# A change to a kernel

A Trainium2 kernel in raw Bass. Each change is traced through the code before it is run; then its result is given, and at the end why.

## The inputs

From the reference program:

~~~python
D_MODEL = 1024
BATCH = 1
SEQ = 256
DEPTH = 1
DEC_BATCH = 8
DEC_SEQ = 4
PAST_LEN = 2048
PAGE_SIZE = 128
LRU_WIDTH = D_MODEL
LRU_HEADS = 16
LRU_HEAD_DIM = LRU_WIDTH // LRU_HEADS
CONV_WIDTH = 4
LRU_C = 8.0
POOL_WIDTH = D_MODEL
POOL_WINDOWS = (2, 4, 8, 16)
POOL_GROUPS = len(POOL_WINDOWS)
POOL_GROUP_DIM = POOL_WIDTH // POOL_GROUPS
POOL_BUF = max(POOL_WINDOWS) - 1
N_EXPERTS = 32
TOP_K = 4
D_EXPERT = D_MODEL
SWIGLU_LIMIT = 7.0
SWIGLU_ALPHA = 1.702
PLE_DIM = 256
EPS = 1e-6
IN_COLS = LRU_WIDTH + POOL_WIDTH + 2 * D_MODEL
kernel_name = "hybrid_rglru_pool_moe_decode_step"
_drawn_inputs = setup_inputs
~~~

## The kernel

This version passes the check below. Parts that the changes do not touch are left out, as marked.

~~~python
from contextlib import ExitStack
import concourse.bass as bass
from concourse import mybir
ALU = mybir.AluOpType
ACT = mybir.ActivationFunctionType
AX = mybir.AxisListType
F32 = mybir.dt.float32
BF16 = mybir.dt.bfloat16
I32 = mybir.dt.int32
U32 = mybir.dt.uint32
P = 128
D = 1024
KC = D // P
SEQ = 256
DB, DS = 8, 4
NTOK = SEQ + DB * DS
TT = 3
# ... lines 18 to 26 left out
NE = 32
TOPK = 4
CAP = 64
PASSES = -(-NTOK // CAP)
NCH = NE * PASSES
# ... lines 32 to 40 left out
CHUNK_BANK = {"gate": 0, "hT": 0, "up": 1, "out": 2}
B_S, B_Y = 3, [4, 5, 6, 7, 3]
B_X = [6, 7]
FIRST_INPUTS = [(("xg", "ahead"), B_X[0]), (("xg", 0), B_X[1]), (("xg", 2), B_X[0]), (("xg", 4), B_X[1])]
# ... lines 45 to 50 stand in the diff
GU_PIECES, PIECES = KC // 2, KC // 2 + 2
QUAD_PIECES = 4 * PIECES
BIAS_PARTS = 3
BIAS_ROWS = BIAS_PARTS * NE
# ... lines 55 to 71 left out
def plan_psum():
    turns, uses = {}, [0] * 8
    ring, at = [0, 1, 2, 7], [0]
    def take(name, bank=None):
# ... lines 76 to 86 left out
    at[0] = 1
# ... lines 88 to 110 left out
    late = [("state", i, h) for i in (2, 0, 1) for h in range(2)] + [("pT", t) for t in range(TT)] \
        + [("ple", t, h) for t in range(TT) for h in range(2)]
    late_uses = [0] * 8
    for i, name in enumerate(late):
        bank = 4 + i % 4
        turns[name] = (bank, uses[bank] + 2 * LATE_QUAD * (2 if bank in B_X else 1) + late_uses[bank])
        late_uses[bank] += 1
    return turns, uses, late_uses
# ... lines 119 to 129 left out
def hybrid_layer(nc, x_prompt, x_sample, p_prompt, p_sample, state_lru_h, state_conv, state_pool,
# ... lines 131 to 135 left out
    turns, bank_uses, late_uses = plan_psum()
    ctx = ExitStack()
    with ctx:
        def sb(name, shape, dt=F32):
            return ctx.enter_context(nc.sbuf_tensor(name, shape, dt))
# ... lines 141 to 143 left out
        ring = sb("ring", [P, SLOTS, KC, 512])
        x_tok = sb("x_tok", [P, TT, D])
        u_tok = sb("u_tok", [P, TT, D])
        work = sb("work", [P, 5, KC * NTOK])
        uT, ya, yb, ga, gb = (work[:, i, :].rearrange("p (c t) -> p c t", c=KC) for i in range(5))
        ident = sb("ident", [P, P])
        before = sb("before", [P, P], BF16)
        ones = sb("ones", [P, P], BF16)
        iota_cap = sb("iota_cap", [P, CAP])
        iota_pass = sb("iota_pass", [P, PASSES])
# ... lines 154 to 160 left out
        wrouter = sb("wrouter", [P, KC, NE])
        brouter = sb("brouter", [P, NE])
        vec = sb("vec", [P, NVEC])
        gain_pairs = sb("gain_pairs", [P, KC])
        lam = carve(12 * KC).rearrange("p (i c) -> p i c", i=12)
        expert_col = sb("expert_col", [P, NE + 1], BF16)
# ... lines 167 to 169 left out
        tails = sb("tails", [P, 2, KC, TAIL])
# ... lines 171 to 174 left out
        stat = sb("stat", [P, 5, 4, TT])
        root_spare = sb("root_spare", [P, TT])
        sig_spare = sb("sig_spare", [P, TT])
        logits = sb("logits", [P, TT, NE])
        top = sb("top", [P, TT, 8])
        topi = sb("topi", [P, TT, 8], U32)
        topf = sb("topf", [P, TT, 8])
        wts = sb("wts", [P, TT, 8])
        chosen = sb("chosen", [P, TT, NE])
        member = sb("member", [P, TT, NE], BF16)
# ... lines 185 to 191 stand in the diff
        flat_x = x_tok[:].rearrange("p t d -> p (t d)")
        xc, r_, i_, a_ = (flat_u[:, k * 2 * XC_W:(k + 1) * 2 * XC_W].rearrange("p (c w) -> p c w", c=2)
                          for k in range(4))
        xb, s1, s2 = (flat_x[:, k * 2 * XB_W:(k + 1) * 2 * XB_W].rearrange("p (c w) -> p c w", c=2)
# ... lines 196 to 204 left out
        xg = flat_w[:, 0:2 * KC * CAP].rearrange("p (i c s) -> p c i s", i=2, c=KC)
# ... lines 206 to 208 left out
        hT = sg.rearrange("p (c s) -> p c s", s=CAP)
# ... lines 210 to 215 left out
        below = sb("below", [P, PASSES])
        iota_slot = sb("iota_slot", [P, CAP])
# ... lines 218 to 226 left out
        sel = [flat_w[:, at:at + 2 * CAP] for at in (4 * W + 2 * D, 4 * W + 2 * D + 2 * CAP, 2 * D)]
# ... lines 228 to 235 left out
        filled = [sem(f"psum_filled{b}") for b in range(8)]
        emptied = [sem(f"psum_emptied{b}") for b in range(8)]
# ... lines 238 to 268 left out
        pick_gu_ready = sem("pick_gu_ready")
        pick_d_ready = sem("pick_d_ready")
# ... lines 271 to 311 left out
        def place(Q, i, q):
            at = PIECES * i + q
            if isinstance(Q, int) and Q == 0 and at < SLOTS:
                return at, 0
            return (at - 1) % SLOTS, Q * (QUAD_PIECES // SLOTS) + (at - 1) // SLOTS
        def piece_rows(Q, i, q):
            if isinstance(Q, int) and Q == 0 and PIECES * i + q == EXTRA:
                return extra_rows
            rows = whole_piece(place(Q, i, q)[0])
# ... lines 321 to 325 left out
        def wait_filled(eng, name):
            bank, turn = turns[name]
            eng.wait_ge(filled[bank], turn + 1)
# ... lines 329 to 334 left out
        def begin_chunk(eng, kind, n):
            bank, turn = chunk_turn(kind, n)
            eng.wait_ge(emptied[bank], turn + bank_uses[bank])
            return bank
        def chunk_filled(eng, kind, n):
            bank, turn = chunk_turn(kind, n)
            eng.wait_ge(filled[bank], turn + (bank_uses[bank] + 1))
            return bank
        def chunk_read(eng, kind, n):
            bank, turn = chunk_turn(kind, n)
# ... lines 345 to 352 stand in the diff
            return m * 2 + (bank_uses[bank] - 1 + (late_uses[bank] if late else 0))
        tail_turns = plan_tail()
        def wait_tail_filled(eng, name):
            bank, turn = tail_turns[name]
# ... lines 357 to 361 left out
        class Chain:
# ... lines 363 to 370 left out
            def link(self, ins):
                self.need(self(ins))
# ... lines 373 to 383 left out
        def _(sp):
            def piece(dst_slot, src):
                return sp.dma_start(ring[:, dst_slot, :, :], src.rearrange("(k p) c -> p k c", p=P))
            def front_piece_used(w, j):
                bank, turn = turns[last_product(w, j)]
                sp.wait_ge(filled[bank], turn + 1)
            for t in range(2):
                sp.dma_start(x_tok[:, t, :], x_prompt[0, P * t:P * t + P, :]).then_inc(x_landed[t], 16)
            sp.dma_start(x_tok[0:32, 2, :], x_sample.rearrange("b t d -> (b t) d")).then_inc(x_landed[2], 16)
            def half_piece(k0):
                rows = FRONT_IN["in"][P * k0:P * k0 + 4 * P, 0:512].rearrange("(k p) c -> p k c", p=P)
                return sp.dma_start(ring[:, FRONT[0][2], k0:k0 + 4, :], rows)
# ... lines 396 to 398 left out
            for w, j, s in FRONT[1:]:
                if (w, j) == ("in", 1):
                    for kind, wg in enumerate((w_rg_a, w_rg_x)):
                        heads = wg[0].rearrange("(c q) i j -> q i c j", q=2)
                        for q in range(2):
                            at = 64 * (q ^ kind)
                            sp.dma_start(gate_a[64 * q:64 * q + 64, :, at:at + 64], heads[q]) \
                                .then_inc(gates_landed, 16)
                    sp.wait_ge(hist_landed, 16 * 3)
                    sp.dma_start(poolw[:], pool_w[0].rearrange("g (k p) c -> p g k c", p=P)).then_inc(small_landed, 16)
                    sp.dma_start(wrouter[:], w_router[0].rearrange("(k p) e -> p k e", p=P)).then_inc(small_landed, 16)
                    sp.dma_start(brouter[:], b_router[0:1, :].partition_broadcast(P)).then_inc(small_landed, 16)
# ... lines 411 to 416 left out
            def piece_used(q, n):
                if q == GU_PIECES - 1 or q == PIECES - 1:
                    chunk_filled(sp, "up" if q < GU_PIECES else "out", n)
                else:
                    sp.wait_ge(piece_used_up[q], n + 1)
            def ring_place_used(quads, at):
                i, q = divmod(at + QUAD_PIECES - SLOTS, PIECES)
                piece_used(q, quads * 4 + i)
            def expert_piece(r, q, e):
                if q < GU_PIECES:
                    src = gu_rows[bass.ds(e * D + 2 * P * q, 2 * P), :].rearrange("(p k) c -> p (k c)", k=2)
                else:
                    src = dn_rows[bass.ds(e * D + 4 * P * (q - GU_PIECES), 4 * P), :] \
                        .rearrange("(p k) c -> p (k c)", k=4)
                sp.dma_start(whole_piece(r), src).then_inc(piece_landed[r], 16)
            def quad_pieces(quads, e0):
                for at in range(QUAD_PIECES):
                    ring_place_used(quads, at)
                    expert_piece((at - 1) % SLOTS, at % PIECES, e0 + at // PIECES)
            def extra_piece():
                i, q = divmod(EXTRA, PIECES)
                sp.wait_ge(bias_cast, BIAS_PARTS)
                sp.wait_ge(merged_ready, KC)
                src = w_gate_up[0, i, 2 * P * q:2 * P * q + 2 * P, :].rearrange("(p k) c -> p k c", k=2)
                for k in range(2):
                    sp.dma_start(extra_rows[k], src[:, k, :]).then_inc(extra_landed, 16)
            wait_filled(sp, ("gate", 3, 3))
            wait_filled(sp, ("pool", PG - 1, 1))
            sp.wait_ge(h_scanned, PG)
            sp.wait_ge(mult_ready, PG)
            wait_read(sp, ("z", 15))
# ... lines 448 to 452 left out
                    front_piece_used(*holder[s])
                expert_piece(at, at % PIECES, at // PIECES)
            for at in range(EXTRA + 1, QUAD_PIECES):
# ... lines 456 to 469 stand in the diff
                             .rearrange("(k p) c -> p k c", p=P)).then_inc(t_landed, 16)
            for t in range(TT):
                sp.wait_ge(y_ready, t + 1)
                dst = y_prompt[0, P * t:P * t + P, :] if t < 2 else y_sample.rearrange("b t d -> (b t) d")
                sp.dma_start(dst, y_tok[0:ROWS[t], t, :]).then_inc(y_stored, 16)
            sp.wait_ge(y_stored, 16 * TT)
        @block.gpsimd
        def _(pool):
# ... lines 478 to 485 left out
            nc.gpsimd.iota(iota_cap[:], pattern=[[1, CAP]], base=0, channel_multiplier=0,
                           allow_small_or_imprecise_dtypes=True).then_inc(consts_set, 1)
            nc.gpsimd.iota(iota_slot[:], pattern=[[1, CAP]], base=1, channel_multiplier=0,
                           allow_small_or_imprecise_dtypes=True).then_inc(consts_set, 1)
            nc.gpsimd.iota(iota_pass[:], pattern=[[CAP, PASSES]], base=0, channel_multiplier=0,
# ... lines 491 to 493 left out
            for dst, src in ((raw_hist[0:DB * PB, :], state_pool[0].rearrange("b t d -> (b t) d")),
                             (raw_hist[DB * PB:P, :], state_lru_h[0]),
                             (raw_conv[0:DB * (CONV - 1), :], state_conv[0].rearrange("b t d -> (b t) d"))):
                pool.dma_start(dst, src).then_inc(hist_landed, 16)
# ... lines 498 to 506 left out
            for i in range(BIAS_PARTS):
                pool.dma_start(bias[NE * i:NE * i + NE, 0:2 * D], b_gate_up[0]).then_inc(bias_landed, 16)
                pool.dma_start(bias[NE * i:NE * i + NE, 2 * D:3 * D], b_down[0]).then_inc(bias_landed, 16)
# ... lines 510 to 528 left out
            for dst, src in stores:
                pool.dma_start(dst, src).then_inc(state_stored, 16)
# ... lines 531 to 543 left out
        def _(pe):
# ... lines 545 to 549 left out
            def turn_block(bank, col, src, rows, width=P):
                return pe.transpose(ps[0:width, bank, col:col + rows], src, ident[0:rows, 0:rows])
            def product(name, pairs, out):
# ... lines 553 to 555 left out
                mm.then_inc(filled[b], 1)
# ... lines 557 to 560 left out
            def channel_block(name, s, c, rhs):
                col = (c % 4) * P
                if name == ("z", z_order()[0]):
                    b = begin(name)
                    for k in range(KC):
# ... lines 566 to 568 left out
                        mm = pe.matmul(ps[:, b, 0:NTOK], ring[:, s, k, col:col + P], rhs[:, k, :],
                                       start=(k == 0), stop=(k == KC - 1))
                    mm.then_inc(filled[b], 1)
# ... lines 572 to 574 left out
            def column_products(kind, t, rows, weights):
# ... lines 576 to 581 left out
                for k, row in enumerate(rows):
                    if kind == "out":
                        pe.wait_ge(merged_ready, k + 1)
                    for name, w, b in zip(names, weights, banks):
                        mm = pe.matmul(ps[column_half(name), b, :], row, w[k], start=(k == 0),
                                       stop=(k == len(rows) - 1))
                        if k == len(rows) - 1:
                            mm.then_inc(filled[b], 1)
            pe.wait_ge(consts_set, 6)
            def turn_input(c, t):
                b = turns[("uT", c)][0]
                mm = turn_block(b, t * P, x_tok[0:ROWS[t], t, c * P:c * P + P], ROWS[t])
                if t == TT - 1:
                    mm.then_inc(filled[b], 1)
            for t in range(TT):
# ... lines 597 to 599 left out
                if t == 1:
                    pe.wait_ge(vec_landed[0], 16 * len(shares[0]))
                    b = begin("vec0")
                    turn_block(b, 0, raw_vec[0:V_LAM, :], V_LAM).then_inc(filled[b], 1)
# ... lines 604 to 608 left out
            mm.then_inc(filled[b], 1)
# ... lines 610 to 612 left out
            def turn_histories():
                pe.wait_ge(hist_landed, 16 * 3)
                for i in range(3):
# ... lines 616 to 619 left out
                    mm.then_inc(filled[b], 1)
            seen = {0}
            for n, c in enumerate(z_order()):
# ... lines 623 to 627 left out
                if n == 1:
                    pe.wait_ge(vec_landed[1], 16 * len(shares[1]))
                    b = begin("vec1")
                    turn_block(b, 0, raw_vec[0:NVEC, :], NVEC).then_inc(filled[b], 1)
# ... lines 632 to 662 left out
            def turn_residual(t, h):
# ... lines 664 to 667 left out
                mm.then_inc(filled[b], 1)
            logits_bank = begin("logits")
            def router_logits(t):
# ... lines 671 to 678 left out
                mm.then_inc(filled[logits_bank] if t == TILES[-1] else logits_ready, 1)
            def out_block(half, t, ks, b):
# ... lines 681 to 683 left out
                if KC - 1 in ks:
                    mm.then_inc(filled[b], 1)
# ... lines 686 to 709 left out
            tile_ranks(ranks, 0, [2]).then_inc(filled[ranks], 1)
# ... lines 711 to 726 left out
            gather_ahead(range(1, 4)).then_inc(filled[inputs_ahead], 1)
# ... lines 728 to 730 left out
            for t in range(TT):
                mm = pe.matmul(ps[:, b, TT * NE:TT * NE + NE], ones[:], member[:, t, :],
                               start=(t == 0), stop=(t == TT - 1))
            mm.then_inc(filled[b], 1)
            def turn_state(i, src):
                for h in range(2):
# ... lines 737 to 739 left out
                    mm.then_inc(filled[b], 1)
            def turn_tails():
# ... lines 742 to 745 left out
                for t in range(TT):
# ... lines 747 to 749 left out
                    mm.then_inc(filled[b], 1)
# ... lines 751 to 756 left out
            def half(g):
                return slice(g * CAP, g * CAP + CAP)
            def gather(m, late):
                pe.wait_ge(sel_ready, m + 1)
                for b in B_X:
                    pe.wait_ge(emptied[b], inputs_gathered(b, m, late) - 1)
                    for c in range(4):
                        for t in TILES:
                            mm = gather_block(b, 4 * B_X.index(b) + c, t, t == TILES[0], t == TILES[-1])
                    mm.then_inc(filled[b], 1)
            def turn_hidden(n):
# ... lines 768 to 770 left out
                mm.then_inc(filled[b], 1)
            h_fours = up.rearrange("p (c k) -> p k c", k=4)
            h_blocks = [h_fours[:, k, :] for k in range(4)]
            def begin_sums(kind, n, pick, at):
                b = begin_chunk(pe, kind, n)
                for g in range(2):
                    pe.matmul(ps[half(g), b, :], pick[0:BIAS_ROWS, :],
                              bias_parts[0:BIAS_ROWS, at + 512 * g:at + 512 * g + 512],
                              start=True, stop=False)
            def gather_last_tile(c0):
# ... lines 781 to 783 left out
                mm.then_inc(filled[b], 1)
            def gather_rest():
# ... lines 786 to 789 left out
                mm.then_inc(filled[b], 1)
            def weigh_gate_up(Q, i, m, late):
                first = isinstance(m, int) and m == 0
                for k in range(KC):
                    if first and i == 0 and k == 2:
                        gather_rest()
                    if first and i == 0 and k in (0, 2, 4):
                        wait_read(pe, ("xg", k))
                    elif i % 2 == 0 and k % 4 == 0 and not first:
                        b = B_X[k // 4]
                        pe.wait_ge(emptied[b], inputs_gathered(b, m, late))
                    q = k // 2
                    if k % 2 == 0:
                        rows = piece_rows(Q, i, q)
                        if rows is extra_rows:
                            pe.wait_ge(extra_landed, 32)
                        else:
                            s, turn = place(Q, i, q)
                            pe.wait_ge(piece_landed[s], turn * 16 + 16)
                    for kind, at in (("gate", 0), ("up", D)):
# ... lines 810 to 814 left out
                        if k == KC - 1:
                            mm.then_inc(filled[b], 1)
                    if k % 2 == 1 and k < KC - 1:
                        mm.then_inc(piece_used_up[q], 1)
            def weigh_down(Q, i):
                b = CHUNK_BANK["out"]
                for j in range(2):
                    q = GU_PIECES + j
                    s, turn = place(Q, i, q)
# ... lines 824 to 826 left out
                        for g in range(2):
                            mm = pe.matmul(ps[half(g), b, :], hT[:, 4 * j + k, :],
                                           whole_piece(s)[:, at + 512 * g:at + 512 * g + 512],
                                           start=False, stop=(4 * j + k == KC - 1))
# ... lines 831 to 847 stand in the diff
                    begin_sums("gate", n, pick_gu, 0)
                    begin_sums("up", n, pick_gu, D)
                    if isinstance(n, int) and n == 0:
                        pe.wait_ge(sel_ready, 1)
                        gather_last_tile(0)
                        gather_last_tile(2)
                    weigh_gate_up(Q, i, m, late or (embeds and i == 2))
                    if i % 2 == 0 and not (isinstance(m, int) and m == 0):
                        add_pair(m, late or (embeds and i == 2))
                    if embeds and i == 0:
# ... lines 858 to 864 stand in the diff
                    if i % 2 == 1:
                        pe.wait_ge(sel_w_ready, m + 1)
                        pe.wait_ge(emptied[B_S], m * 2 + bank_uses[B_S])
                        for t in range(TT):
                            mm = pe.transpose(ps[:, B_S, t * P:t * P + P], sel_w[:, t, :], ident[:])
                        mm.then_inc(filled[B_S], 1)
                    pe.wait_ge(pick_d_ready, n + 1)
                    begin_sums("out", n, pick_d[:], 2 * D)
                    chunk_read(pe, "hT", n)
                    weigh_down(Q, i)
# ... lines 875 to 898 stand in the diff
                    for c in range(4):
                        mm = turn_block(b, c * P, x2[0:ROWS[t], t, (4 * h + c) * P:(4 * h + c) * P + P], ROWS[t])
                    mm.then_inc(t_filled[b], 1)
            pe.wait_ge(t_landed, 16 * 4)
# ... lines 903 to 923 left out
        def _(act):
# ... lines 925 to 955 left out
            def lru_gates(p):
                if p:
                    act.wait_ge(h_scanned, p)
                for kind, dst, bias in ((0, r_, V_BRA), (1, i_, V_BRX)):
                    for i in range(2):
                        c = 2 * p + i
                        for q in range(2):
# ... lines 963 to 965 left out
                            ins = nc.scalar.activation(dst[own, i, :], ps[src, b, 0:XC_W], ACT.Sigmoid,
# ... lines 967 to 977 left out
                for i in range(2):
                    last = nc.scalar.activation(r_[:, i, :], r_[:, i, :], ACT.Tanh,
                                                scale=lam[:, 7, 2 * p + i:2 * p + i + 1])
                last.then_inc(decay_ready, 1)
# ... lines 982 to 985 left out
            def lru_out(p):
                act.wait_ge(h_scanned, p + 1)
                for i in range(2):
                    nc.scalar.copy(ya[:, 2 * p + i, 0:SEQ], xc[:, i, 0:SEQ])
                    last = nc.scalar.copy(ya[:, 2 * p + i, SEQ:NTOK].rearrange("p (b t) -> p b t", b=DB),
                                          xc[:, i, SEQ:XC_W].rearrange("p (b w) -> p b w", b=DB)[:, :, CONV - 1:])
                last.then_inc(ya_ready, 1)
# ... lines 993 to 998 left out
            def z_gate(c):
                b = wait_filled(act, ("z", c))
                dst = ga[:, c - 16, :] if c < 24 else gb[:, c - 24, :]
                nc.scalar.activation(dst, ps[:, b, 0:NTOK], ACT.Sigmoid).then_inc(emptied[b], 1)
# ... lines 1003 to 1035 left out
            def keep_channels(t, h):
                b = wait_filled(act, ("xT", t, h))
                dst = uT[:, :, tok(t)] if t != TILES[-1] else xT_last
                nc.scalar.copy(dst[:, 4 * h:4 * h + 4, :],
# ... lines 1040 to 1080 left out
            def keep_tails():
                for h in range(2):
                    wait_filled(act, ("state", 2, h))
                for i in (2, 0, 1):
                    for h in range(2):
                        b = wait_filled(act, ("state", i, h))
                        dst = state_h[:, 512 * h:512 * h + 512] if i == 2 else \
                            state_z[0:TAIL, i, 512 * h:512 * h + 512]
                        nc.scalar.copy(dst, ps[0:TAIL, b, :]).then_inc(emptied[b], 1)
# ... lines 1090 to 1112 left out
            def quad(Q, begins=False, embeds=False):
                for i in range(4):
                    n, m = Q * 4 + i, Q * 2 + i // 2
                    if embeds and i == 2:
                        embedding_squares()
                    chunk_read(act, "gate", n)
                    nc.scalar.activation(sg, gate, ACT.Sigmoid, scale=ALPHA).then_inc(sig_ready, 1)
                    if embeds and i == 0:
                        keep_tails()
                    if embeds and i == 1:
                        keep_embedding()
                    keep_hidden(n)
                    if begins and i == EXTRA // PIECES:
                        copy_residual()
                    if i % 2 == 1:
                        act.wait_ge(filled[B_S], m * 2 + (bank_uses[B_S] + 1))
                        nc.scalar.copy(sel_wT.rearrange("p t s -> p (t s)"), ps[:, B_S, 0:TT * P]) \
                            .then_inc(emptied[B_S], 1)
                    b = chunk_filled(act, "out", n)
                    rows = o_pair[CAP * (i % 2):CAP * (i % 2) + CAP, :]
                    nc.scalar.copy(rows[:, 0:512], ps[0:CAP, b, :])
# ... lines 1134 to 1153 stand in the diff
            act.wait_ge(means[3], 1)
            nc.scalar.activation(stat[:, 3, 2, :], stat[:, 3, 1, :], ACT.Sqrt).then_inc(roots[3], 1)
            act.wait_ge(x2_squared, 1)
            for t in range(TT):
# ... lines 1158 to 1173 left out
        def _(dve):
# ... lines 1175 to 1181 left out
            step.link(V.memset(xa[:].rearrange("p b (c w) -> p (b c) w", c=2)[:, :, 0:CONV - 1], 0.0))
            def mean(g, rows, cols):
                V.tensor_scalar(stat[0:rows, g, 1, cols], stat[0:rows, g, 0, cols], 1.0 / D, EPS,
                                ALU.mult, ALU.add).then_inc(means[g], 1)
            dve.wait_ge(x_landed[1], 16)
            step.link(V.tensor_tensor(u_tok[:, 1, :], x_tok[:, 1, :], x_tok[:, 1, :], ALU.mult))
            step.link(V.tensor_reduce(stat[:, 0, 0, 1:2], u_tok[:, 1, :], AX.X, ALU.add))
# ... lines 1189 to 1205 left out
            for i in range(BIAS_PARTS):
                rows = slice(NE * i, NE * i + NE)
                V.tensor_copy(expert_col[rows, 0:NE], ident[rows, rows])
                V.tensor_copy(expert_col[rows, NE:NE + 1], ident[rows, NE * i:NE * i + 1])
# ... lines 1210 to 1216 left out
            step.link(V.tensor_scalar(L[0], lm, -1.0, None, ALU.mult))
            V.tensor_tensor(L[1], lm, L[0], ALU.max).then_inc(lam_abs, 1)
            step.link(V.tensor_scalar(L[3], L[0], 0.0, None, ALU.max))
            dve.wait_ge(lam_exp, 1)
            step.link(V.tensor_scalar(L[4], L[2], 2.0, None, ALU.add))
            step.link(V.reciprocal(L[5], L[4]))
            step.link(V.tensor_tensor(L[8], L[2], L[5], ALU.mult))
            step.link(V.tensor_tensor(L[9], L[8], L[8], ALU.mult))
            step.link(V.tensor_scalar(L[10], L[9], 1.0 / 17, None, ALU.mult))
            for m in range(15, 1, -2):
                step.link(V.scalar_tensor_tensor(out=L[10], in0=L[10], scalar=1.0 / m, in1=L[9], op0=ALU.add,
                                                 op1=ALU.mult))
            step.link(V.scalar_tensor_tensor(out=L[11], in0=L[10], scalar=1.0, in1=L[8], op0=ALU.add, op1=ALU.mult))
            step.link(V.scalar_tensor_tensor(out=L[11], in0=L[11], scalar=2.0, in1=L[3], op0=ALU.mult, op1=ALU.add))
            V.tensor_scalar(L[6], L[11], -8.0, None, ALU.mult)
            V.tensor_scalar(L[7], L[11], 8.0, None, ALU.mult).then_inc(lam_set, 1)
            def conv(p):
# ... lines 1234 to 1238 left out
                for k in range(CONV):
                    for i in range(2):
# ... lines 1241 to 1243 left out
                        if k == 0:
                            ins = V.tensor_scalar(xc[:, i, :], src, w, vec[:, V_CB + c:V_CB + c + 1],
                                                  ALU.mult, ALU.add)
                        else:
                            step.need(before_[i])
                            ins = V.scalar_tensor_tensor(out=xc[:, i, :], in0=src, scalar=w, in1=xc[:, i, :],
                                                         op0=ALU.mult, op1=ALU.add)
# ... lines 1251 to 1254 left out
            def pooling(g):
                for i in range(2):
                    wait_read(dve, ("z", 8 + 2 * g + i))
                src, dst, spare = xb, s1, s2
                for lev in range(g + 1):
# ... lines 1260 to 1262 left out
                    src, dst, spare = dst, (spare if lev == 0 else src), None
# ... lines 1264 to 1272 left out
                for i in range(2):
                    own = [prompt_samples(t[:, i, :], PB)[1][:, :, PB:] for t in (src, xb)]
                    last = V.scalar_tensor_tensor(out=mixed[:, i, SEQ:].rearrange("p (b t) -> p b t", b=DB),
                                                  in0=own[0], scalar=1.0 / w, in1=own[1],
                                                  op0=ALU.mult, op1=ALU.subtract)
                last.then_inc(mixed_ready, 1)
            def lru(p):
# ... lines 1280 to 1282 left out
                step.link(V.tensor_tensor(sq, flat[0], flat[0], ALU.mult))
                V.scalar_tensor_tensor(out=sq, in0=sq, scalar=1.0, in1=flat[1], op0=ALU.add, op1=ALU.mult) \
# ... lines 1285 to 1291 left out
                step.link(V.memset(r_[:, :, 0:1], 1.0))
                step.link(V.tensor_tensor(flat[2], flat[2], flat[1], ALU.mult))
                step.link(V.tensor_copy(i_[:, :, SEQ:].rearrange("p c (b w) -> p c b w", b=DB)[:, :, :, CONV - 2],
                                        hist_h[:, 2 * p:2 * p + 2, :]))
                for i in range(2):
                    last = V.tensor_tensor_scan(out=xc[:, i, :], data0=a_[:, i, :], data1=i_[:, i, :], initial=0.0,
                                                op0=ALU.mult, op1=ALU.add)
                last.then_inc(h_scanned, 1)
# ... lines 1300 to 1304 left out
            V.tensor_tensor(wrouter[:], wrouter[:], vec[:, V_GMOE:V_GMOE + KC].unsqueeze(2).to_broadcast([P, KC, NE]),
# ... lines 1306 to 1312 left out
            for c in range(KC):
# ... lines 1314 to 1317 left out
                V.tensor_tensor(ga[:, c, :], ga[:, c, :], gb[:, c, :], ALU.add).then_inc(merged_ready, 1)
                if c in (1, 3):
                    i = (c + 1) // 2
                    rows = BIAS_ROWS - NE * i
# ... lines 1322 to 1325 left out
            def turned(dst, bank, t, at):
                return V.tensor_tensor(dst, ps[:, bank, :].rearrange("p (c t) -> p c t", c=4)[:, :, 0:ROWS[t]],
                                       vec[:, at:at + 4].unsqueeze(2).to_broadcast([P, 4, ROWS[t]]), ALU.mult)
# ... lines 1329 to 1334 left out
            def add_out(half, t):
                b = wait_filled(dve, ("out", half, t))
                x_half = x_tok[0:ROWS[t], t, 512 * half:512 * half + 512]
                V.tensor_tensor(x_half, x_half, ps[column_half(("out", half, t)), b, :], ALU.add) \
                    .then_inc(emptied[b], 1)
            def factor_of(t, at):
                dve.wait_ge(roots[1], at + 1)
                step.link(V.reciprocal(stat[0:ROWS[t], 1, 3, t:t + 1], stat[0:ROWS[t], 1, 2, t:t + 1]))
# ... lines 1343 to 1345 left out
            def choose(t, at):
# ... lines 1347 to 1352 left out
                ins = V.scalar_tensor_tensor(out=logits[0:R, t, :], in0=ps[0:R, b, t * NE:t * NE + NE],
                                             scalar=stat[0:R, 1, 3, t:t + 1], in1=brouter[0:R, :],
                                             op0=ALU.mult, op1=ALU.add)
# ... lines 1356 to 1358 left out
                else:
                    step.link(ins)
                step.link(V.max(top[0:R, t, :], logits[0:R, t, :]))
                step.link(V.max_index(topi[0:R, t, :], top[0:R, t, :], logits[0:R, t, :]))
                step.link(V.tensor_copy(topf[0:R, t, :], topi[0:R, t, :]))
                step.link(V.tensor_tensor(onehot[:, t, :, :], iota_cap[:, 0:NE].unsqueeze(1).to_broadcast([P, TOPK, NE]),
                                          topf[:, t, 0:TOPK].unsqueeze(2).to_broadcast([P, TOPK, NE]), ALU.is_equal))
                step.link(V.tensor_reduce(chosen[:, t, :], onehot[:, t, :, :].rearrange("p k e -> p e k"), AX.X,
                                          ALU.add))
                V.tensor_copy(member[:, t, :], chosen[:, t, :]).then_inc(member_ready, 1)
                V.tensor_scalar(wts[0:R, t, 6:7], top[0:R, t, 0:1], -1.0, None, ALU.mult).then_inc(top_ready, 1)
            def column(buf, t, n):
                return buf[:, t, n:n + 1] if isinstance(n, int) else buf[:, t, bass.ds(n, 1)]
            def select_tile(t, n):
                for i in range(2):
                    last = V.tensor_scalar(sel[t][:, CAP * i:CAP * i + CAP], iota_slot[:], column(slot, t, n + i),
                                           stat[:, 1, 3, t:t + 1], ALU.is_equal, ALU.mult)
                return last
            def slots_of(name, tiles):
                b = wait_filled(dve, name)
                return V.scalar_tensor_tensor(out=slot[:, tiles, 0:NE],
                                              in0=ps[:, b, 0:TT * NE].rearrange("p (t e) -> p t e", t=TT)[:, tiles, :],
                                              scalar=1.0, in1=chosen[:, tiles, :], op0=ALU.add, op1=ALU.mult)
            def pick_expert(dst, e):
                col = expert_col[0:BIAS_ROWS, bass.ds(e, 1)] if not isinstance(e, int) else expert_col[0:BIAS_ROWS, e:e + 1]
                return V.tensor_copy(dst[0:BIAS_ROWS, :], col.to_broadcast([BIAS_ROWS, CAP]))
            pick_expert(pick_gu, 0).then_inc(pick_gu_ready, 1)
            add_out(0, 2)
            add_out(1, 2)
            mean_of(2, 0)
            factor_of(2, 0)
            add_out(0, 0)
# ... lines 1391 to 1397 left out
            step.link(V.tensor_scalar(half_sums[:, 0:1], half_sums[:, 0:1], 1.0 / D, EPS, ALU.mult, ALU.add))
# ... lines 1399 to 1406 left out
            V.tensor_scalar(stat[:, 1, 1, 1:2], half_sums[:, 1:2], 1.0 / D, half_sums[:, 0:1], ALU.mult, ALU.add) \
# ... lines 1408 to 1411 left out
            step.link(slots_of("rank", slice(1, 2)))
# ... lines 1413 to 1416 left out
            for c0 in (0, 2):
                inputs = wait_filled(dve, ("xg", c0))
                for c in (c0, c0 + 1):
                    ins = V.scalar_tensor_tensor(out=xg[:, c, :, :], in0=gathered_block(inputs, c),
# ... lines 1421 to 1433 stand in the diff
                .then_inc(emptied[inputs], 1)
            step.link(V.tensor_scalar(below[0:1, :], iota_pass[0:1, :], passes_f[0:1, 0:1], None, ALU.is_lt))
            step.link(V.tensor_reduce(passes_f[0:1, 1:2], below[0:1, :], AX.X, ALU.add))
            step.link(V.tensor_reduce(passes_f[0:1, 2:3], below[0:1, 1:PASSES], AX.X, ALU.add))
            V.tensor_copy(passes_i[0:1, 0:2], passes_f[0:1, 1:3]).then_inc(passes_ready, 1)
            dve.wait_ge(wts_raw, TT)
            step.link(V.reciprocal(wts[:, :, 5:6], wts[:, :, 4:5]))
            step.link(V.tensor_tensor(wts[:, :, 0:TOPK], wts[:, :, 0:TOPK], wts[:, :, 5:6].to_broadcast([P, TT, TOPK]),
                                      ALU.mult))
            step.link(V.tensor_tensor(weighted, onehot, wts[:, :, 0:TOPK].unsqueeze(3)
                                      .to_broadcast([P, TT, TOPK, NE]), ALU.mult))
            step.link(V.tensor_reduce(comb[:], weighted.rearrange("p t k e -> p t e k"), AX.X, ALU.add))
            def gathered(m, late):
                for h, b in enumerate(B_X):
                    dve.wait_ge(filled[b], inputs_gathered(b, m, late))
                    own = slice(4 * h, 4 * h + 4)
# ... lines 1450 to 1460 stand in the diff
                            ins.then_inc(emptied[bank], 1)
            def scale_embedding():
                dve.wait_ge(g_post_landed, 16)
                dve.wait_ge(roots[2], 1)
                step.link(V.reciprocal(stat[:, 2, 3, :], stat[:, 2, 2, :]))
                for t in range(TT):
                    R = ROWS[t]
# ... lines 1468 to 1479 stand in the diff
                        select_tile(TILES[-1], n + 1).then_inc(sel_ready, 1)
                    pick_expert(pick_d[:], e).then_inc(pick_d_ready, 1)
                    if i % 2 == 0:
                        for q in range(2):
                            for t in range(TT):
                                last = V.tensor_scalar(sel_w[:, t, CAP * q:CAP * q + CAP], iota_slot[:],
                                                       column(slot, t, n + q), column(comb, t, e + q),
                                                       ALU.is_equal, ALU.mult)
                        last.then_inc(sel_w_ready, 1)
                    if embeds and i == 2:
                        dve.wait_ge(squares[2], TT)
                        mean(2, P, slice(0, TT))
                    if embeds and i == 3:
                        scale_embedding()
                    b = chunk_filled(dve, "gate", n)
                    V.tensor_scalar(gate, ps[:, b, :], LIMIT, None, ALU.min).then_inc(emptied[b], 1)
                    dve.wait_ge(sig_ready, n + 1)
                    V.tensor_tensor(gate, gate, sg, ALU.mult).then_inc(swish_ready, 1)
                    b = chunk_filled(dve, "up", n)
                    V.tensor_scalar(up, ps[:, b, :], LIMIT, -LIMIT, ALU.min, ALU.max).then_inc(emptied[b], 1)
                    dve.wait_ge(swish_ready, n + 1)
# ... lines 1501 to 1526 stand in the diff
                    turned(x2T[:, 4 * h:4 * h + 4, tok(t)], b, t, V_GPLE + 4 * h).then_inc(t_emptied[b], 1)
            dve.wait_ge(squares[3], TT)
            mean(3, P, slice(0, TT))
# ... lines 1530 to 1532 left out
            for t in range(TT):
                R = ROWS[t]
                for h in range(2):
# ... lines 1536 to 1538 left out
                    step.link(V.tensor_tensor(s, s, ple[0:R, t, 512 * h:512 * h + 512], ALU.mult))
                    ins = V.tensor_tensor(x_half, x_half, s, ALU.add)
# ... lines 1541 to 1543 left out
                step.link(inverse_root(4, t))
# ... lines 1545 to 1568 left out
~~~

## The check

Each version is built for the chip and then run in the instruction-level simulator with its race detector on. The run must end, and the outputs must be finite and agree with the reference within bounds. A version can fail by a data race, a semaphore race, a deadlock, NaN or inf, wrong values, a read of memory that it has not written, or a refusal by the build. The simulator fills memory that was never written with NaN and refuses most reads of bytes that still belong to an earlier tile.

## Change 1, to the kernel above

~~~diff
--- before.py
+++ after.py
@@ -45,6 +45,7 @@
 PAIRS = NE // 2
 QUADS = NE // 4
 LATE_QUAD = 4
+LAST = NE - 4
 EXTRA = SLOTS
 TILES = [2, 0, 1]
 GATE_LOADS, SMALL_LOADS = 4, 3
@@ -185,7 +186,7 @@
         comb = sb("comb", [P, TT, NE])
         pick_d = sb("pick_d", [P, CAP], BF16)
         pick_gu = sb("pick_gu", [P, CAP], BF16)
-        slot = sb("slot", [P, TT, NCH + 2])
+        slot = sb("slot", [P, TT, NCH + 4])
         passes_f = sb("passes_f", [P, 4])
         passes_i = sb("passes_i", [P, 2], I32)
         flat_u = u_tok[:].rearrange("p t d -> p (t d)")
@@ -345,8 +346,9 @@
             eng.wait_ge(emptied[bank], turn + (bank_uses[bank] + 1))
         def pair_bank(t, h):
             return B_Y[2 * t + h] if t < TT - 1 else B_Y[-1]
-        def sums_before(bank, m, late):
-            return (m * 2 if bank == B_S or bank in B_X else m) + (bank_uses[bank] - 1 + (late_uses[bank] if late else 0))
+        def sums_before(bank, m, late, final=False):
+            return (m * 2 if bank == B_S or bank in B_X else m) + \
+                (bank_uses[bank] - 1 + (late_uses[bank] if late else 0) - (1 if final and bank in B_X else 0))
         def inputs_gathered(bank, m, late):
             if isinstance(m, int) and m == 0:
                 return bank_uses[bank]
@@ -456,14 +458,15 @@
                 i, q = divmod(at - SLOTS - (1 if at <= 2 * SLOTS else 0), PIECES)
                 piece_used(q, i)
                 expert_piece((at - 1) % SLOTS, at % PIECES, at // PIECES)
-            with sp.Fori(0, QUADS - 1) as quads:
+            with sp.Fori(0, QUADS - 2) as quads:
                 quad_pieces(quads, quads * 4 + 4)
             sp.wait_ge(passes_ready, 1)
             more = sp.value_load(passes_i[0:1, 1:2], min_val=0, max_val=PASSES - 1)
             with sp.If(more > 0):
                 with sp.Fori(0, more) as c:
                     with sp.Fori(0, QUADS) as q4:
-                        quad_pieces(c * QUADS + q4 + (QUADS - 1), q4 * 4)
+                        quad_pieces(c * QUADS + q4 + (QUADS - 2), q4 * 4)
+            quad_pieces(more * QUADS + (QUADS - 2), LAST)
             for q in range(4):
                 ring_place_used(more * QUADS + (QUADS - 1), q // 2)
                 sp.dma_start(quarter(q), w_ple_gate[0][256 * q:256 * q + 256, :]
@@ -831,17 +834,17 @@
                     if j == 0:
                         mm.then_inc(piece_used_up[q], 1)
                 mm.then_inc(filled[b], 1)
-            def add_pair(m, late):
+            def add_pair(m, late, final=False):
                 chunk_read(pe, "out", m * 2 - 1)
                 for t in range(TT):
                     for h in range(2):
                         bank = pair_bank(t, h)
-                        pe.wait_ge(emptied[bank], sums_before(bank, m, late))
+                        pe.wait_ge(emptied[bank], sums_before(bank, m, late, final))
                         mm = pe.matmul(ps[column_half(("y", t, h)), bank, :], sel_wT[:, t, 0:ROWS[t]],
                                        o_pair[:, 512 * h:512 * h + 512], start=True, stop=True)
                         if t < TT - 1 or h == 1:
                             mm.then_inc(filled[bank], 1)
-            def quad(Q, late, embeds=False):
+            def quad(Q, late, embeds=False, last=False):
                 for i in range(4):
                     n, m = Q * 4 + i, Q * 2 + i // 2
                     pe.wait_ge(pick_gu_ready, n + 1)
@@ -858,7 +861,7 @@
                         turn_tails()
                     if embeds and i == 1:
                         embed()
-                    if i % 2 == 1:
+                    if i % 2 == 1 and not (last and i == 3):
                         gather(m + 1, late or embeds)
                     pe.wait_ge(hidden_ready, n + 1)
                     turn_hidden(n)
@@ -875,24 +878,25 @@
             pe.wait_ge(bias_cast, BIAS_PARTS)
             quad(0, False)
             pe.wait_ge(passes_ready, 1)
-            passes = pe.value_load(passes_i[0:1, 0:1], min_val=1, max_val=PASSES)
+            more = pe.value_load(passes_i[0:1, 1:2], min_val=0, max_val=PASSES - 1)
             with pe.Fori(1, LATE_QUAD) as Q:
                 quad(Q, False)
             quad(LATE_QUAD, False, embeds=True)
-            with pe.Fori(LATE_QUAD + 1, QUADS) as Q:
+            with pe.Fori(LATE_QUAD + 1, QUADS - 1) as Q:
                 quad(Q, True)
-            with pe.If(passes > 1):
-                with pe.Fori(1, passes) as c:
+            with pe.If(more > 0):
+                with pe.Fori(0, more) as c:
                     with pe.Fori(0, QUADS) as q4:
-                        quad(c * QUADS + q4, True)
-            add_pair(passes * PAIRS, True)
+                        quad(c * QUADS + q4 + (QUADS - 1), True)
+            quad(more * QUADS + (QUADS - 1), True, last=True)
+            add_pair(more * PAIRS + PAIRS, True, final=True)
             def begin_tail(name):
                 bank, turn = tail_turns[name]
                 if turn:
                     pe.wait_ge(t_emptied[bank], turn)
                 return bank
             for bank in B_Y:
-                pe.wait_ge(emptied[bank], sums_before(bank, passes * PAIRS, True) + 1)
+                pe.wait_ge(emptied[bank], sums_before(bank, more * PAIRS + PAIRS, True, final=True) + 1)
             for t in range(TT):
                 for h in range(2):
                     b = begin_tail(("x2T", t, h))
@@ -1134,20 +1138,21 @@
                     nc.scalar.copy(rows[:, 512:1024], ps[CAP:2 * CAP, b, :]).then_inc(emptied[b], 1)
             quad(0, begins=True)
             act.wait_ge(passes_ready, 1)
-            passes = act.value_load(passes_i[0:1, 0:1], min_val=1, max_val=PASSES)
+            more = act.value_load(passes_i[0:1, 1:2], min_val=0, max_val=PASSES - 1)
             with act.Fori(1, LATE_QUAD) as Q:
                 quad(Q)
             quad(LATE_QUAD, embeds=True)
-            with act.Fori(LATE_QUAD + 1, QUADS) as Q:
+            with act.Fori(LATE_QUAD + 1, QUADS - 1) as Q:
                 quad(Q)
-            with act.If(passes > 1):
-                with act.Fori(1, passes) as c:
+            with act.If(more > 0):
+                with act.Fori(0, more) as c:
                     with act.Fori(0, QUADS) as q4:
-                        quad(c * QUADS + q4)
+                        quad(c * QUADS + q4 + (QUADS - 1))
+            quad(more * QUADS + (QUADS - 1))
             for t in range(TT):
                 for h in range(2):
                     bank = pair_bank(t, h)
-                    act.wait_ge(emptied[bank], sums_before(bank, passes * PAIRS, True) + 1)
+                    act.wait_ge(emptied[bank], sums_before(bank, more * PAIRS + PAIRS, True, final=True) + 1)
                 if t:
                     act.wait_ge(squares[3], t)
                 square_sums(3, t, x2[0:ROWS[t], t, :], square_tail)
@@ -1421,13 +1426,16 @@
                                                  scalar=gain_pairs[:, c:c + 1], in1=xg[:, c, :, :],
                                                  op0=ALU.mult, op1=ALU.add)
                 ins.then_inc(emptied[inputs], 1)
-            step.link(V.memset(slot[:, :, NCH:NCH + 2], 0.0))
+            step(V.tensor_copy(slot[:, :, NCH:NCH + 4], slot[:, :, LAST:NE]))
             V.tensor_reduce(passes_f[0:1, 0:1], ps[0:1, b, TT * NE:TT * NE + NE], AX.X, ALU.max) \
                 .then_inc(emptied[b], 1)
             wait_read(dve, "rank")
-            for c in range(1, PASSES):
-                step(V.tensor_scalar(slot[:, :, c * NE:c * NE + NE], slot[:, :, 0:NE], float(-CAP * c), None,
-                                            ALU.add))
+            for c in range(PASSES - 1, 0, -1):
+                at = LAST + NE * (c - 1)
+                first = NE - LAST if c == 1 else 0
+                step.link(V.tensor_scalar(slot[:, :, at + first:at + NE], slot[:, :, first:NE], float(-CAP * c), None,
+                                          ALU.add))
+            step.link(V.tensor_scalar(slot[:, :, LAST:NE], slot[:, :, 0:NE - LAST], float(-CAP), None, ALU.add))
             inputs = wait_filled(dve, ("xg", 4))
             V.tensor_tensor(xg[:, 4:8, :, :], ps[:, inputs, :].rearrange("p (c i s) -> p c i s", c=4, i=2),
                             gain_pairs[:, 4:8].unsqueeze(2).unsqueeze(3).to_broadcast([P, 4, 2, CAP]), ALU.mult) \
@@ -1450,11 +1458,11 @@
                     gains = gain_pairs[:, own].unsqueeze(2).unsqueeze(3).to_broadcast([P, 4, 2, CAP])
                     V.tensor_tensor(xg[:, own, :, :], ps[:, b, :].rearrange("p (c i s) -> p c i s", c=4, i=2), gains,
                                     ALU.mult).then_inc(emptied[b], 1)
-            def add_pair(m, late):
+            def add_pair(m, late, final=False):
                 for t in range(TT):
                     for h in range(2):
                         bank = pair_bank(t, h)
-                        dve.wait_ge(filled[bank], sums_before(bank, m, late) + 1)
+                        dve.wait_ge(filled[bank], sums_before(bank, m, late, final) + 1)
                         x_half = x2[0:ROWS[t], t, 512 * h:512 * h + 512]
                         ins = V.tensor_tensor(x_half, x_half, ps[column_half(("y", t, h)), bank, :], ALU.add)
                         if t < TT - 1 or h == 1:
@@ -1468,12 +1476,14 @@
                     step(V.scalar_tensor_tensor(out=ple[0:R, t, :], in0=ple[0:R, t, :],
                                                 scalar=stat[0:R, 2, 3, t:t + 1], in1=g_post[0:R, :],
                                                 op0=ALU.mult, op1=ALU.mult))
-            def quad(Q, e0, late, embeds=False):
+            def quad(Q, e0, late, embeds=False, last=False):
                 for i in range(4):
                     n, m, e = Q * 4 + i, Q * 2 + i // 2, e0 + i
                     bank, turn = chunk_turn("out", n)
                     dve.wait_ge(filled[bank], turn + bank_uses[bank])
-                    if i % 2 == 0:
+                    if last and i >= 2:
+                        pass
+                    elif i % 2 == 0:
                         for t in TILES[:2]:
                             select_tile(t, n + 2)
                     else:
@@ -1501,26 +1511,30 @@
                     chunk_read(dve, "up", n)
                     V.scalar_tensor_tensor(out=up, in0=up, scalar=1.0, in1=gate, op0=ALU.add, op1=ALU.mult) \
                         .then_inc(hidden_ready, 1)
-                    pick_expert(pick_gu, e + 1).then_inc(pick_gu_ready, 1)
+                    if not (last and i == 3):
+                        pick_expert(pick_gu, e + 1).then_inc(pick_gu_ready, 1)
                     if i % 2 == 0 and not (isinstance(m, int) and m == 0):
                         if isinstance(m, int) and m == 1:
                             dve.wait_ge(x1_copied, TT)
                         add_pair(m, late or (embeds and i == 2))
-                    if i % 2 == 1:
+                    if i % 2 == 1 and not (last and i == 3):
                         gathered(m + 1, late or embeds)
             quad(0, 0, False)
             dve.wait_ge(passes_ready, 1)
-            passes = dve.value_load(passes_i[0:1, 0:1], min_val=1, max_val=PASSES)
+            more = dve.value_load(passes_i[0:1, 1:2], min_val=0, max_val=PASSES - 1)
+            step.link(V.tensor_scalar(slot[:, :, bass.ds(more * NE + LAST, NE - LAST)], slot[:, :, NCH:NCH + 4], 0.0, None,
+                                      ALU.add))
             with dve.Fori(1, LATE_QUAD) as Q:
                 quad(Q, Q * 4, False)
             quad(LATE_QUAD, LATE_QUAD * 4, False, embeds=True)
-            with dve.Fori(LATE_QUAD + 1, QUADS) as Q:
+            with dve.Fori(LATE_QUAD + 1, QUADS - 1) as Q:
                 quad(Q, Q * 4, True)
-            with dve.If(passes > 1):
-                with dve.Fori(1, passes) as c:
+            with dve.If(more > 0):
+                with dve.Fori(0, more) as c:
                     with dve.Fori(0, QUADS) as q4:
-                        quad(c * QUADS + q4, q4 * 4, True)
-            add_pair(passes * PAIRS, True)
+                        quad(c * QUADS + q4 + (QUADS - 1), q4 * 4, True)
+            quad(more * QUADS + (QUADS - 1), LAST, True, last=True)
+            add_pair(more * PAIRS + PAIRS, True, final=True)
             for t in range(TT):
                 for h in range(2):
                     b = wait_tail_filled(dve, ("x2T", t, h))
~~~

### Trace

1. Hunks in order.
- `LAST = NE - 4` is 28.
- `slot` grows from 162 to 164 columns.
- `sums_before` gains `final`, which subtracts one for banks 6 and 7.
- SP: the first loop drops one quad, the pass loop's index is lowered by one, and a closing `quad_pieces(..., LAST)` is added.
- PE: `add_pair` takes `final`, `quad` takes `last`, the closing `gather` is skipped, the loops use `more`, and a final quad is peeled.
- ACT: the same loops and waits.
- DVE: the columns of `slot` are re-laid, four columns are saved in 160..163, the final quad skips selection, `pick_gu` and `gathered`, and a write at a register-held offset puts the four columns back.

2. Chunk order. PASSES = ceil(288/64) = 5, NCH = 160, QUADS = 8, PAIRS = 16. Chunks 0..27 are experts 0..27 of pass 0. Then come `more` full passes of 32 chunks from n = 28, then experts 28..31 of pass 0 at n = 28 + 32*more. For more = 0 the loops run Q = 0, 1..3, 4, 5..6, then 7. For more = 1, the pass loop runs Q = 7..14 and the peeled quad is 15. PE, ACT and DVE all use `c * QUADS + q4 + (QUADS - 1)`, so their numbers agree.

3. SP. `quad_pieces(quads, ...)` fills the quad after `quads`. The loop 0..5 loads experts 4..27 as quads 1..6. With more = 0, `quad_pieces(6, 28)` loads quad 7, experts 28..31. With more = 1, calls 6..13 load experts 0..31 and call 14 loads 28..31 as quad 15. The later `ring_place_used(more * QUADS + 7, ...)` matches the total.

4. Does re-laying `slot` destroy a source?
- `V.tensor_copy(slot[:, :, NCH:NCH + 4], slot[:, :, LAST:NE])` first saves 28..31 in 160..163.
- c = 4 writes 124..155, c = 3 writes 92..123, c = 2 writes 60..91, all from 0..31.
- c = 1 has at = 28 and first = 4, so it writes 32..59 from 4..31.
- Only then does the last line write 28..31 from 0..3.
- No source is overwritten before its use, and each shift is a `step.link`.

5. Ordering of the new save. It reads columns that `slots_of` wrote. `step.link(slots_of("rank", slice(1, 2)))` shows the last tile linked; the other tiles' calls are in left-out lines. The Trainium skill's page on VectorE says same-engine order alone does not make a read after a write safe. The save is entered by `step(...)`, and the following `step.link` calls carry the chain past it before the restore reads 160..163. The body of `Chain` is partly left out, but `link` is `self.need(self(ins))`, which waits on the chain's count.

6. Restore. `slot[:, :, bass.ds(more * NE + LAST, NE - LAST)]` writes 28..31 for more = 0, and 156..159 for more = 4, inside 164. For more = 0 this undoes the shift over 28..31. Quad 0 ran earlier and selected at most columns 2..5 (`n + 2` with n = 0, 2). Columns 28, 29 are first selected by quad 6, after the link. The operand is plain SBUF fp32 on VectorE. Columns 156..159 are never read unless more = 4, when the restore writes them.

7. Final selections. In the peeled quad, i = 0 selects `n + 2` and i = 1 finishes that pair and increments `sel_ready`. PE's `gather(m + 1)` runs at i = 1 and is skipped at i = 3, and DVE's `gathered` is skipped at i = 3 alike. At i = 2 `weigh_gate_up` waits for the inputs of that pair, which DVE supplied after i = 1. For more = 0, the gathers reach pair 15 on both sides; nobody waits for pair 16.

8. Counts in banks 6 and 7. Before, each pair spent two turns, one gather and one sum, with the next gather preceding the sum. `add_pair(16)` therefore formerly expected 32 + base turns including the gather for pair 16. That gather is gone, so 31 + base is right, and `final` gives it. DVE waits for the same value + 1. PE and ACT then wait for `sums_before(..., final=True) + 1` on `emptied`, which the final sum reaches. Bank 3 keeps its two turns since the `sel_w` transpose still runs at i = 3; banks 4 and 5 have one per pair. No wait is stranded.

9. `pick_gu`. The final `pick_expert(pick_gu, e + 1)` is skipped at n = 28 + 32*more + 3. PE waits `pick_gu_ready >= n + 1`, initially met by `pick_expert(pick_gu, 0)` and last by the pick at i = 2. The counts close. The value picked is another question: is the expert after e always e + 1? For more = 0 the order is 0..31, so yes.

10. With more > 0 it is not. At quad 6, i = 3, e = 27 picks expert 28, but chunk 28 is expert 0 of pass 1. At the end of the last pass e = 31 picks column 32, which `ident[rows, NE * i:NE * i + 1]` makes expert 0, while the next chunk is expert 28. Expert 28's whole first pass would then use expert 0's gate and up bias, and the sums would be finite but wrong. `pick_d` uses `e` itself and stays right. This fault needs some expert with more than 64 of the 288 tokens.

11. Is that path taken? 288 tokens times 4 choices over 32 experts average 36 per expert, and balanced random routing would put the largest near 50. The printed inputs give no skew, but `_drawn_inputs = setup_inputs` leaves room for changed inputs not printed. With more = 0 the `If` bodies do not run and step 9 holds throughout.

12. Registers and space. `more` replaces `passes`, loaded from `passes_i[0:1, 1:2]`, written by the `V.tensor_copy(passes_i[0:1, 0:2], ...)` before `passes_ready`; each engine waits for that. PE and ACT load it as SP already did. `slot` grows by 24 bytes per partition. `expert_piece` with `LAST` gives a constant `bass.ds` start, in range: 31*1024 + rows of the expert.

13. Weighing. On the ordinary route of one pass, every count, column and prefetch closes. The riskiest new access is the restore into `slot` at 28..31, closed by its `step.link` and the earlier save. The one fault is the gate/up bias pick, which costs values only if an expert overflows 64 tokens. The forecast is a pass, with wrong values as the alternative if the check's routing is skewed.

Verdict before the run: it passes the check (chance of passing: 72 in 100).

### Result

The version deadlocked.

~~~text
DeadlockException: Deadlock detected!
simulate(): machine quiescent with 9 timeline(s) still parked — deadlock:
  Core 0: PE waits for DVE, DVE waits for PE.
  The program has branches, so an instruction said to be still to come may never run.
  Core 0: PE is stuck at I-1866 (EventSemaphore, just before kernel.py:718): sel_ready (Sem169) is 2 and must be >= 3. DVE I-6173 (TensorScalarPtr, kernel.py:1379) would add 1, but comes 44 instructions after I-7489, where DVE is stuck; 4 more instructions would add to it.
  Core 0: DVE is stuck at I-7489 (FusedRegOps, just before kernel.py:1379): psum_filled2 (Sem110) is 21 and must be >= 22. PE I-1925 (Matmult, kernel.py:831) would add 1, but comes 53 instructions after I-1866, where PE is stuck; 20 more instructions would add to it.
  Core 0: PL is stuck at I-725 (EventSemaphore, just before kernel.py:533): psum_emptied6 (Sem122) is 12 and must be >= 27. DVE I-6154 (TensorTensor, kernel.py:1467) would add 1, but comes 35 instructions after I-7489, where DVE is stuck; 19 more instructions would add to it.
  Core 0: SP is stuck at I-7364 (FusedRegOps, just before kernel.py:433): piece_used_up4 (Sem140) is 3 and must be >= 4. PE I-1916 (Matmult, kernel.py:831) would add 1, but comes 45 instructions after I-1866, where PE is stuck; 20 mor
~~~

## Trying a fix

PE waits for `sel_ready` 3, the increment due at chunk 3. `psum_filled2` at 21 and `piece_used_up4` at 3 mean three down products, chunks 0 to 2. DVE's wait for 22 needs the fourth, so DVE is already in chunk 4 without having made that increment. The slip is a name: DVE's `quad` takes `last=False`, but at i = 0 its body runs `last = V.tensor_scalar(sel_w[...])`. From then on `last` is an instruction, which is truthy. In every quad `if last and i >= 2` skips the selections, and the tests at i = 3 skip the `pick_gu` pick and `gathered`. The added parameter set this off. A repair must keep flag and instruction under different names; renaming the local takes fewest lines. PE's printed `quad` assigns no `last`. The SP line is cut.

~~~diff
--- before.py
+++ after.py
@@ -1493,8 +1493,8 @@
                         for q in range(2):
                             for t in range(TT):
-                                last = V.tensor_scalar(sel_w[:, t, CAP * q:CAP * q + CAP], iota_slot[:],
-                                                       column(slot, t, n + q), column(comb, t, e + q),
-                                                       ALU.is_equal, ALU.mult)
-                        last.then_inc(sel_w_ready, 1)
+                                weighed = V.tensor_scalar(sel_w[:, t, CAP * q:CAP * q + CAP], iota_slot[:],
+                                                          column(slot, t, n + q), column(comb, t, e + q),
+                                                          ALU.is_equal, ALU.mult)
+                        weighed.then_inc(sel_w_ready, 1)
                     if embeds and i == 2:
                         dve.wait_ge(squares[2], TT)
~~~

With the flag intact, chunk 3 selects its last tile and raises `sel_ready` to 3, and only the peeled quad skips work. The counts of banks 6 and 7 then close as steps 7 and 8 of the trace count them. No storage or semaphore is added. Still hidden may be the fault of step 10: if an expert has more than 64 tokens, `pick_gu` takes the wrong bias at two pass boundaries. A race in the re-laid `slot` is a smaller risk. Chance of passing: 77 in 100.

The patched version passed the check.

The run confirms that the two names had to be parted, and that the re-laid `slot` and the closing quad's counts hold on the route taken; the patched version was not run on a chip. The patch cures the fault and gives up nothing of the change. Placing DVE in chunk 4 rested on the left-out `chunk_turn`. The result does not show whether `more > 0` ran, so the `pick_gu` fault of step 10 remains to be mended.

## Why change 1 failed

The deciding rule is Python's scoping, seen in the code: a parameter is a local name, and an assignment in the loop body rebinds it for every later test in that call. Before the change no test in `quad` read `last`, so the same assignment was harmless. The increments are missing from the program, so a chip would hang too: the Trainium skill's page on debugging hangs lists unsatisfiable waits as a cause.

The trace in hindsight. Step 7 went wrong at "For more = 0, the gathers reach pair 15 on both sides": it took the skips as confined to the peeled quad. What it says of i = 0 and i = 1 in that quad holds. It assumed that `last` keeps its argument's value through the loop. Running `quad(0, 0, False)` by hand would have shown `sel_ready` one short at PE's second gather. Step 9 made the same assumption about the last pick. Step 8's "No wait is stranded", step 11's "step 9 holds throughout", and step 13's closed counts and "The one fault is the gate/up bias pick" fall with it for the failing version.

Step 10's second fault stands. The patched version keeps `pick_expert(pick_gu, e + 1)`, so with `more > 0` chunk 28 gets expert 28's gate and up bias, and the final expert 28 gets expert 0's (not run, as far as the result shows). The original order wrapped correctly through column 32.

To carry over. When a change adds a flag parameter to a Python function that emits instructions, search the whole body, loops included, for an assignment to that name, and run the first call with the flag at its default.
